# A change to a kernel

A Trainium2 kernel in raw Bass. Each change is traced through the code before it is run; then its result is given, and at the end why.

## The inputs

From the reference program:

~~~python
D_MODEL = 1024
BATCH = 1
SEQ = 256
DEPTH = 2
HEAD_DIM = 64
ROPE_DIM = HEAD_DIM // 4
ROPE_THETA = 500000.0
NORM_EPS = 1e-6
NEG = -1e30
BAND_BLOCK = 128
MAX_POS_OFFSET = 4096
NSA_HEADS = D_MODEL // HEAD_DIM
NSA_KV_HEADS = 4
NSA_GROUP = NSA_HEADS // NSA_KV_HEADS
CMP_BLOCK = 32
CMP_STRIDE = 16
CMP_HIDDEN = 4 * HEAD_DIM
SEL_BLOCK = 64
SEL_TOPN = 8
FORCE_SCORE = 1e4
WIN = 512
NSA_Q_CHUNK = 64
NSA_IN = NSA_HEADS * HEAD_DIM + 6 * NSA_KV_HEADS * HEAD_DIM + 3 * NSA_HEADS
DIL_PATTERNS = ((128, 1), (512, 4), (2048, 16))
N_DIL = len(DIL_PATTERNS)
DIL_HEADS = D_MODEL // HEAD_DIM
DIL_IN = N_DIL * 3 * DIL_HEADS * HEAD_DIM
D_FF = ((8 * D_MODEL + 3 * 256 - 1) // (3 * 256)) * 256
N_NSA_LAYERS = (DEPTH + 1) // 2
N_DIL_LAYERS = DEPTH // 2
kernel_name = 'hybrid_nsa_dilated_swiglu_trunk'
_drawn_inputs = setup_inputs
def setup_inputs(seed: int = 0) -> dict:
    key = jax.random.key(seed)
    ks = jax.random.split(key, 20)
    f32 = jnp.float32
    def nrm(k, shape, fan_in):
        return jax.random.normal(k, shape, f32) * (fan_in ** -0.5)
    def gain(k, shape):
        return 1.0 + 0.02 * jax.random.normal(k, shape, f32)
    nA, nB = N_NSA_LAYERS, N_DIL_LAYERS
    x = jax.random.normal(ks[0], (BATCH, SEQ, D_MODEL), f32)
    positions = (jax.random.randint(ks[1], (BATCH, 1), 0, MAX_POS_OFFSET, jnp.int32)
                 + jnp.arange(SEQ, dtype=jnp.int32)[None, :])
    return {
        'x': x,
        'positions': positions,
        'norm_mix_pre': gain(ks[2], (DEPTH, D_MODEL)),
        'norm_mix_post': gain(ks[3], (DEPTH, D_MODEL)),
        'norm_ffn_pre': gain(ks[4], (DEPTH, D_MODEL)),
        'norm_ffn_post': gain(ks[5], (DEPTH, D_MODEL)),
        'ffn_w_gu': nrm(ks[6], (DEPTH, D_MODEL, 2 * D_FF), D_MODEL),
        'ffn_w_down': nrm(ks[7], (DEPTH, D_FF, D_MODEL), D_FF),
        'nsa_w_in': nrm(ks[8], (nA, D_MODEL, NSA_IN), D_MODEL),
        'nsa_cmp_pos': 0.1 * jax.random.normal(ks[9], (nA, CMP_BLOCK, HEAD_DIM), f32),
        'nsa_cmp_wk1': nrm(ks[10], (nA, CMP_BLOCK * HEAD_DIM, CMP_HIDDEN), CMP_BLOCK * HEAD_DIM),
        'nsa_cmp_wk2': nrm(ks[11], (nA, CMP_HIDDEN, HEAD_DIM), CMP_HIDDEN),
        'nsa_cmp_wv1': nrm(ks[12], (nA, CMP_BLOCK * HEAD_DIM, CMP_HIDDEN), CMP_BLOCK * HEAD_DIM),
        'nsa_cmp_wv2': nrm(ks[13], (nA, CMP_HIDDEN, HEAD_DIM), CMP_HIDDEN),
        'nsa_w_o': nrm(ks[14], (nA, NSA_HEADS * HEAD_DIM, D_MODEL), NSA_HEADS * HEAD_DIM),
        'dil_w_in': nrm(ks[15], (nB, D_MODEL, DIL_IN), D_MODEL),
        'dil_w_o': nrm(ks[16], (nB, DIL_HEADS * HEAD_DIM, D_MODEL), DIL_HEADS * HEAD_DIM),
    }
def setup_inputs(seed=0):
    import zlib
    import numpy as np
    out = dict(_drawn_inputs(seed))
    spreads = {}
    factors = {'norm_ffn_post': 3.511}
    for name, (base, spread) in spreads.items():
        noise = np.random.default_rng([zlib.crc32(name.encode()), seed]).standard_normal(out[name].shape)
        drawn = base * np.exp(spread * noise) if base else spread * noise
        out[name] = __import__('jax').numpy.asarray(drawn.astype(out[name].dtype))
    for name, factor in factors.items():
        out[name] = (out[name] * factor).astype(out[name].dtype)
    return out
~~~

## The kernel

This version passes the check below. Parts that the changes do not touch are left out, as marked.

~~~python
from contextlib import ExitStack
import numpy as np
import concourse.bass as bass
from concourse import mybir
ALU = mybir.AluOpType
ACT = mybir.ActivationFunctionType
AX = mybir.AxisListType.X
F32 = mybir.dt.float32
F32R = mybir.dt.float32r
BF16 = mybir.dt.bfloat16
I32 = mybir.dt.int32
P = 128
D = 1024
S = 256
MT = S // P
KT = D // P
DH = 64
H = D // DH
HK = 4
G = H // HK
FF = 2816
FJ = FF // 256
EPS = 1e-6
NEG = -1e30
SCALE = DH ** -0.5
ROT = DH // 4
THETA = 500000.0
CMP, STRIDE = 32, 16
# ... lines 29 to 39 left out
FFN_PIECES = 3 * FJ
N_DIL = N_FFN0 + FFN_PIECES
N_DILO = N_DIL + 36
# ... lines 43 to 48 stand in the diff
    if g == 0:
        return qk + [(V01, 0), (V2, 0)]
    return [(V01, 0)] + [(V2, 0)] * (g == 2) + qk
class Tile:
    def __init__(self, e, g, chunk, kind, pat, m, qk_no):
        self.e, self.g, self.chunk, self.kind, self.pat, self.m, self.qk_no = e, g, chunk, kind, pat, m, qk_no
def dil_tiles():
    tiles, chunk, qk_no = [], 0, 0
    for g in range(DIL_G):
# ... lines 58 to 61 left out
        for i, m in order:
            kind, pat = kinds[i]
# ... lines 64 to 67 left out
TILES = dil_tiles()
# ... lines 69 to 75 left out
class Piece:
# ... lines 77 to 81 left out
    def slot(self):
# ... lines 83 to 89 left out
        for first in (N_FFN0, N_FFN1):
# ... lines 91 to 99 left out
def view(t, off, dims, p0=0, n=P):
    width = int(np.prod(t.shape[1:]))
    return bass.AP(t, p0 * width + off, [[width, n]] + [list(d) for d in dims])
def build(nc, x, positions, norm_mix_pre, norm_mix_post, norm_ffn_pre, norm_ffn_post, ffn_w_gu,
# ... lines 104 to 106 left out
    with ctx:
        place = [(int(nc.sbuf_base) + 31) // 32 * 32]
        def sb(name, shape, dt=F32, at=None):
            size = int(np.prod(shape[1:])) * mybir.dt.size(dt)
            if at is None:
                at = place[0]
                place[0] = (at + size + 31) // 32 * 32
            assert at + size <= nc.sbuf_usable_end, name
            return nc.alloc_sbuf_tensor_at(name, shape, dt, offset=at)
# ... lines 116 to 125 left out
        h = sb("h", [P, MT, D])
        at_tmp = zone(MT * D * 4)
# ... lines 128 to 135 stand in the diff
        w2v = sb("w2v", [P, 2, DH], at=at_gp + 1024)
        hid_k = sb("hid_k", [P, 2, 64], at=at_gp + 1536)
        e_hid = sb("e_hid", [P, 256], at=at_gp + 2048)
        gates_t = sb("gates_t", [48, S], at=at_gp + 2048)
        hid_r = sb("hid_r", [P, 256], at=at_gp + 3072)
        rows = [sb("rows_mix", [16, P], at=at_gp + 3072), sb("rows_rest", [32, P], at=at_gp + 3584)]
        at_a = zone(45056)
# ... lines 143 to 149 left out
        k_both = sb("k_both", [P, 2, HK, S], at=at_a + 20480)
        v_nsa = sb("v_nsa", [P, 2, MT, HK * DH], at=at_a + 28672)
        vc_bd = sb("vc_bd", [64, HK, G * DH], at=at_a + 32768)
        pc_t = sb("pc_t", [64, 2 * HK, P], at=at_a + 36864)
# ... lines 154 to 163 stand in the diff
        h_rows = nc.dram_tensor("h_rows", (S, D), F32, kind="Internal").ap()
        at_s = zone(10240)
# ... lines 166 to 168 left out
        end_lo = sb("end_lo", [P, 512], F32R, at=at_s + 6144)
        stage_rot = sb("stage_rot", [P, MT, 512], at=at_s)
# ... lines 171 to 181 stand in the diff
        cos2 = sb("cos2", [P, MT, ROT])
        sin2 = sb("sin2", [P, MT, ROT])
# ... lines 184 to 187 left out
        rs = sb("rs", [P, MT])
        rs_post = sb("rs_post", [P, MT])
# ... lines 190 to 195 stand in the diff
        mx_c = sb("mx_c", [P, MT, H])
        l_c = sb("l_c", [P, MT, H])
        pos_i = sb("pos_i", [P, MT], I32, at=at_a + 8192)
        pos_f = sb("pos_f", [P, MT], at=at_a + 8256)
# ... lines 200 to 204 left out
        ps = ctx.enter_context(nc.psum_tensor("ps", [P, 8, 512], F32))
        def bank(b, off=0, n=512):
            return ps[:, b, off:off + n]
# ... lines 208 to 226 left out
        def qk_slot(g, pat):
            return (3 * g + pat) % 4
        OT_BANK, PT_BANK = 7, 6
        def score_bank(w):
            return 4 + w % 2
        def ot_home(kt):
            return (ot_hi_s, ot_lo_s, kt) if kt < 6 else (xt_hi, xt_lo, kt)
        def dil_unit(i):
# ... lines 235 to 243 stand in the diff
        hi_ready, lo_ready, piece_used = sem("hi_ready"), sem("lo_ready"), sem("piece_used")
# ... lines 245 to 258 left out
        h_ready = [[sem(f"h_ready{b}_{half}") for half in range(2)] for b in range(5)]
# ... lines 260 to 265 stand in the diff
        xt_ready = [sem(f"xt_ready{b}") for b in range(4)]
        proj_done = [sem(f"proj_done{i}") for i in range(2)]
        proj_out = [sem(f"proj_out{i}") for i in range(2)]
# ... lines 269 to 281 left out
        scores = [sem(f"scores{i}") for i in range(2)]
# ... lines 283 to 286 left out
        pt_out = [sem(f"pt_out{i}") for i in range(2)]
# ... lines 288 to 298 left out
        def _(sp):
            def load(pc, *parts):
                for k, (src, c, dims) in enumerate(parts):
                    if pc.n0 >= RING and k == 0:
                        sp.wait_ge(piece_used, pc.n0 - RING + 1)
                    sp.dma_start(view(w_raw, pc.slot * PIECE + c, dims), src)\
                      .then_inc(raw_loaded[pc.slot][k], 16)
# ... lines 306 to 324 left out
            def cmp_w1(pc, half):
                sp.wait_ge(piece_used, pc.n0 - RING + 1)
                for k, (w, dst) in enumerate(((nsa_cmp_wk1, w1_k), (nsa_cmp_wv1, w_raw))):
                    wv = w[0].rearrange("(k p) c -> p k c", p=P)
                    sp.dma_start(view(dst, pc.slot * PIECE, [[256, 8], [1, 256]]),
                                 wv[:, 8 * half:8 * half + 8, :]).then_inc(raw_loaded[pc.slot][k], 16)
# ... lines 331 to 338 left out
            def ffn_loads(n0, layer):
# ... lines 340 to 347 left out
                def step(pc, j):
# ... lines 349 to 381 left out
        def _(pool):
            done = [0]
            def link(ins):
                done[0] += 1
# ... lines 386 to 393 stand in the diff
                ins = pool.memset(inv_f[:, i:i + 1], f)
            ins.then_inc(rope_ready, 1)
            link(pool.memset(mask_nsa[:, :], 0.0))
            pool.affine_select(out=mask_nsa[:, P:2 * P], in_=mask_nsa[:, P:2 * P], compare_op=ALU.is_ge,
                               fill=-NEG, base=0, pattern=[[-1, P]], channel_multiplier=1)\
                .then_inc(masks_ready, 1)
            for t, good, bad in ((mask_c, 0.0, NEG), (valid_c, 1.0, 0.0)):
                link(pool.memset(t[:, :, :], good))
                pool.affine_select(out=t[:, :, :], in_=t[:, :, :], compare_op=ALU.is_ge, fill=bad,
                                   base=-(CMP - 1), pattern=[[P, MT], [-STRIDE, 16]],
                                   channel_multiplier=1).then_inc(masks_ready, 1)
            link(pool.memset(kc_bd[:, :, :], 0.0))
            link(pool.memset(bd_mask[:, :], 1.0))
            link(pool.affine_select(out=bd_mask[:, :], in_=bd_mask[:, :], compare_op=ALU.is_ge, fill=0.0,
                                    base=0, pattern=[[-16, G]], channel_multiplier=1))
            pool.affine_select(out=bd_mask[:, :], in_=bd_mask[:, :], compare_op=ALU.is_ge, fill=0.0,
                               base=15, pattern=[[16, G]], channel_multiplier=-1).then_inc(masks_ready, 1)
# ... lines 411 to 414 left out
                    .then_inc(gp_loaded[b - 1], 16)
# ... lines 416 to 435 stand in the diff
                pool.wait_ge(h_ready[b][1], MT)
# ... lines 437 to 445 left out
        def _(act):
            def split(n, halves=(0, 1)):
# ... lines 448 to 451 left out
                for k in halves:
                    act.wait_ge(raw_loaded[n.slot][k], n.loaded())
                    if k == 0 and n.woven:
                        act.wait_ge(raw_loaded[n.slot][1], n.loaded())
# ... lines 456 to 458 left out
            def xt_out(b, m, half, gain):
                act.wait_ge(xt_psum[b], 2 * m + half + 1)
                for k in range(4):
                    kt = 4 * half + k
                    src, dst = xt_views(b, m, half, kt, xt_hi)
# ... lines 464 to 466 left out
            def square(b, src, total, done, value):
# ... lines 468 to 471 left out
                dst = tmp[:, k % 2, :] if b == 0 else junk_nsa[k % 2][:, :] if b == 1 else junk[:, k % 2, :]
                act.activation(dst[:, 0:src.shape[-1]], src, ACT.Square,
                               accum_out=ssq[:, total:total + 1]).then_inc(done, 1)
# ... lines 475 to 547 left out
            act.activation(gates_t[:, :], ps[0:48, 3, 0:256], ACT.Copy).then_inc(gate_copied, 1)
# ... lines 549 to 551 left out
            for m in range(MT):
                ins = act.activation(gates[:, m, :], bank(3, 256 + 48 * m, 48), ACT.Copy,
                                     scale=rs[:, m:m + 1])
            ins.then_inc(gate_exp, 1)
            act.wait_ge(gate_exp, 1)
            act.activation(gates[:, :, :], gates[:, :, :], ACT.Exp, scale=-1.0).then_inc(gate_exp, 1)
# ... lines 558 to 567 left out
            def cmp_exp(r):
                act.wait_ge(sc_ready, r + 1)
                p = p_cmp[:, :, 8 * r:8 * r + 8, :]
                act.activation(p, p, ACT.Exp, scale=SCALE).then_inc(pc_exp, 1)
            def cmp_turned(r):
                act.wait_ge(pct_psum, r + 1)
                act.activation(pc_t[:, 4 * r:4 * r + 4, :],
                               view(ps, (2 + r) * 512, [[P, 4], [1, P]], n=64), ACT.Copy).then_inc(pct_out, 1)
            def hid_less():
                act.wait_ge(hid_sum, 1)
                act.activation(e_hid[:, :], bank(3, 0, 256), ACT.Exp, scale=-1.0).then_inc(hid_exp, 1)
# ... lines 579 to 585 left out
            def exp_nsa(w, n):
# ... lines 587 to 590 left out
                for br in range(2):
                    p = t[:, at, br * n:(br + 1) * n]
                    ins = act.activation(p, p, ACT.Exp, bias=mn[:, w % 8, br:br + 1], scale=-1.0,
                                         accum_out=l_u[:, w % 8, br:br + 1])
                ins.then_inc(expd[0], 1)
            def exp_unit(w):
# ... lines 597 to 603 stand in the diff
                act.wait_ge(pt_psum[0], k + 1)
                act.activation(p_t2[:, k % 2, :], bank(PT_BANK), ACT.Copy).then_inc(pt_out[0], 1)
            def ot_hi_nsa(g, j0=0, j1=4):
                r, cols = g // 2, slice(g % 2 * P, g % 2 * P + P)
# ... lines 608 to 745 left out
            h_squares(1, 0)
# ... lines 747 to 784 stand in the diff
            def dil_attend(s):
# ... lines 786 to 859 left out
        def _(dve):
            done = [0]
            def link(ins):
                done[0] += 1
                ins.then_inc(dve_step, 1)
                dve.wait_ge(dve_step, done[0])
# ... lines 866 to 988 left out
            def hid_silu():
# ... lines 990 to 992 left out
                dve.tensor_tensor(hid_r[:, :], bank(3, 0, 256), e_hid[:, :], ALU.mult).then_inc(hid_ready, 1)
# ... lines 994 to 1024 left out
            def mask_part(dst, w, c, n, mask, least):
                return dve.tensor_tensor_reduce(out=dst, in0=bank(score_bank(w), c, n), in1=mask, scale=1.0,
                                                scalar=INF, op0=ALU.add, op1=ALU.min, accum_out=least)
            def mask_pair_nsa(s):
                n = P * (pair_nsa(s)[1] + 1)
                for w in (2 * s, 2 * s + 1):
                    dve.wait_ge(scores[0], w + 1)
# ... lines 1032 to 1038 left out
            def norm_nsa(s):
# ... lines 1040 to 1044 left out
                link(dve.tensor_tensor(r_pair, r_pair, view(gates, m * 48 + H + 8 * r + 2 * j, [[1, 2], [H, 2]]),
                                       ALU.mult))
                t, p_at = probs_of_nsa(2 * s)
                p = view(t, p_at * 512, [[512, 2], [n, 2], [1, n]])
                dve.tensor_tensor(p, p, view(rl, at * 2, [[2, 2], [1, 2], [0, n]]), ALU.mult).then_inc(normed[0], 1)
# ... lines 1050 to 1056 stand in the diff
                dve.wait_ge(ot_hi[0], g + 1 + (j0 > 0))
                dve.tensor_tensor(xt_lo[:, 4 * r + j0:4 * r + j1, cols],
                                  bank(OT_BANK).rearrange("p (a t) -> p a t", a=4)[:, j0:j1, :],
                                  xt_hi[:, 4 * r + j0:4 * r + j1, cols].bitcast(F32), ALU.subtract)\
# ... lines 1061 to 1138 left out
            def ffn(layer, n0):
                def hs_step(j, m):
                    dve.wait_ge(silu_done[layer], ffn_order(j, m) + 1)
                    dve.scalar_tensor_tensor(hs[:, m, :], bank(gu_bank(j, m), 256, 256), rs[:, m:m + 1],
                                             silu[:, m, :], ALU.mult, ALU.mult).then_inc(hs_ready[layer], 1)
# ... lines 1144 to 1149 left out
                def step(j, nx):
# ... lines 1151 to 1189 left out
                ht_out(j, 1)
                if layer == 0:
# ... lines 1192 to 1197 stand in the diff
            norm_nsa(15)
            split(17, (1,))
# ... lines 1200 to 1207 left out
            split(19, (0,))
            add_post(1, 1)
# ... lines 1210 to 1215 stand in the diff
                at, table = x.qk_no % 2 * 512, x.m * ROT
                x16 = view(stage_dil, at, [[DH, 8], [1, ROT]])
                dve.wait_ge(proj_out[1], x.e + 1)
                dve.tensor_tensor(rope_a[:, :, :], x16, view(cos2, table, [[0, 8], [1, ROT]]), ALU.mult)
# ... lines 1220 to 1224 left out
                dve.wait_ge(rope_parts, x.qk_no + 1)
                dve.tensor_tensor(x16, rope_a[:, :, :], rope_b[:, :, :], ALU.add).then_inc(roped[1], 1)
                dve.wait_ge(roped[1], x.qk_no + 1)
            def dil_mask(g, t):
                for w in pair_units(g, t):
# ... lines 1230 to 1236 stand in the diff
            def dil_ot_lo(g, c=0, n=S):
                dve.wait_ge(ot_hi[1], g + 1 + c // P)
# ... lines 1239 to 1264 left out
            for e in range(4, LAST_E):
                k = 2 * TILES[e].chunk + TILES[e].m
                dil_rope(TILES[e - 1])
# ... lines 1268 to 1274 stand in the diff
                dil_attend(2 * e + 1, False)
# ... lines 1276 to 1310 left out
            ffn(1, N_FFN1)
        @block.tensor
        def _(pe):
            owed = [0]
            def mm(o, s, m, start, stop):
                ins = pe.matmul(o, s, m, start=start, stop=stop)
                if owed[0]:
                    owed[0] -= 1
                    ins.then_inc(piece_used, 1)
# ... lines 1320 to 1326 stand in the diff
                    return None
                return ins
            def three(o, s_hi, s_lo, m_hi, m_lo, start, stop):
# ... lines 1330 to 1336 stand in the diff
                    if need:
                        need(half)
                    p = pc + half
                    for u in range(4):
# ... lines 1341 to 1348 stand in the diff
                        if last:
                            ins.then_inc(piece_used, 1)
                    elif done is not None or half_done is not None:
                        ins.then_inc(half_done if done is None else done, 1)
                        owed[0] = int(last)
                    elif last:
                        ins.then_inc(piece_used, 1)
            def xt_turn(b, m, half, src):
                for k in range(4):
                    kt = 4 * half + k
                    ins = turn(xt_bank(b, m, half), k, src[:, m, kt * P:(kt + 1) * P])
# ... lines 1360 to 1366 stand in the diff
            pe.transpose(bank(2, 0, 16), rows[0][:, :], ident[0:16, 0:16]).then_inc(rows_t, 1)
# ... lines 1368 to 1371 left out
            def turn_rest():
                turn_x(1)
                pe.wait_ge(rows_loaded[1], 32)
                pe.transpose(bank(2, 16, 32), rows[1][:, :], ident[0:32, 0:32]).then_inc(rows_t, 1)
            turn_x(0)
            idle_turns(22)
            def nsa_gemm(e, n, mid=None):
                if e >= 2:
                    pe.wait_ge(proj_out[0], e - 1)
                m = e % 2
                need = (lambda half: pe.wait_ge(xt_ready[0], 2 * m + half + 1)) if e < 2 else None
                gemm(m, m, Piece(n), m == 0, m == 1, done=proj_done[0], need=need,
                     mid=mid)
            def turn_cmp(m, banks):
                pe.wait_ge(proj_out[0], m + 1)
# ... lines 1387 to 1401 left out
            def compress():
                for kt in range(16):
# ... lines 1404 to 1407 left out
                    for kv, w1 in enumerate((w1_k, w_raw)):
                        if kt % 8 == 0:
                            pe.wait_ge(raw_loaded[p.slot][kv], p.loaded())
# ... lines 1411 to 1419 left out
            turn_cmp(1, (5, 6))
# ... lines 1421 to 1427 stand in the diff
            for m in range(MT):
                ins = pe.transpose(bank(3, 256 + 48 * m, 48), gates_t[:, m * P:(m + 1) * P], ident[0:48, 0:48])
# ... lines 1430 to 1441 left out
            def q_part(e, kts):
                n, m = (N_Q0, N_Q1)[e // 8], e % 2
                for kt in kts:
                    p, u = Piece(n + kt // 4), kt % 4
                    if kt == 0:
                        pe.wait_ge(proj_out[0], e - 1)
# ... lines 1448 to 1451 left out
                    cols = slice(m * P, (m + 1) * P)
# ... lines 1453 to 1455 left out
                    if kt == KT - 1:
                        ins.then_inc(proj_done[0], 1)
# ... lines 1458 to 1485 left out
            def cmp_turn(r):
                pe.wait_ge(pc_ready, r + 1)
                for k in range(4):
# ... lines 1489 to 1495 stand in the diff
                n = P * (m + 1)
                if s:
                    pe.wait_ge(masked[0], 2 * s)
                for odd in range(2):
                    hd, rows = 8 * r + 2 * j + odd, slice(DH * odd, DH * odd + DH)
                    pe.matmul(bank(score_bank(odd), 0, 2 * n), q_t[rows, hd // 2, m * P:(m + 1) * P],
                              k_both[rows, :, hd // G, 0:n], start=True, stop=True).then_inc(scores[0], 1)
            def probs_nsa(s, odd):
                m, k = pair_nsa(s)[1], turns_nsa(s) + odd
                pe.wait_ge(normed[0], s + 1)
                if k:
                    pe.wait_ge(pt_out[0], k)
# ... lines 1508 to 1512 left out
            def values_nsa(s):
# ... lines 1514 to 1519 left out
                pe.wait_ge(pt_out[0], k + m + 1)
# ... lines 1521 to 1536 left out
            def o_part(b, n, m, c, kts, need):
                for kt in kts:
# ... lines 1539 to 1541 left out
                    hi, lo, at = need(m, kt)
                    cols = slice(m * P, (m + 1) * P)
# ... lines 1544 to 1551 left out
            def o_nsa(m, c, *kts):
                def need(m, kt):
# ... lines 1554 to 1690 left out
            def ffn(layer, n0):
# ... lines 1692 to 1699 left out
                def down(j, m, pc, first=False, last=False, mid=None):
# ... lines 1701 to 1704 left out
                    for i in range(4):
                        k, n = (i % 2, i // 2) if last else (i // 2, i % 2)
                        c = k * D + 512 * n
                        cols = slice(k * S + m * P, k * S + (m + 1) * P)
# ... lines 1709 to 1719 left out
                def step(j, pc):
# ... lines 1721 to 1724 left out
                def need(m):
                    return lambda half: pe.wait_ge(xt_ready[b], 2 * m + half + 1)
                def turn_h():
                    for half in range(2):
                        pe.wait_ge(h_ready[b][half], 2)
                        pe.wait_ge(xt_ready[b], 1 + half)
# ... lines 1731 to 1733 left out
                pe.wait_ge(xt_ready[b], 3)
# ... lines 1735 to 1744 left out
                j, pc, end = FJ - 1, Piece(n0 + 3 * FJ - 4), Piece(n0 + FFN_PIECES - 1)
# ... lines 1746 to 1756 left out
            def turn_rs():
                pe.wait_ge(rs_ready[2], 2)
                for m in range(MT):
                    for par in range(2):
# ... lines 1761 to 1771 stand in the diff
                pe.wait_ge(roped[1], x.qk_no + 1)
                if x.qk_no >= 2:
                    pe.wait_ge(turn_out[1], x.qk_no - 1)
# ... lines 1775 to 1799 stand in the diff
                (m, hp), ws = dil_unit(t), pair_units(g, t)
                if t == 0 and g:
# ... lines 1802 to 1814 stand in the diff
                for g, t in pairs_at(s, 2):
# ... lines 1816 to 1824 left out
            def need(m):
                return lambda half: pe.wait_ge(xt_ready[2], 2 * m + half + 1)
            def between(e):
                def mid():
# ... lines 1829 to 1839 left out
            dil_gemm(TILES[3], None)
            dil_turn(TILES[2])
            turn_rs()
            for e in range(4, LAST_E):
# ... lines 1844 to 1849 stand in the diff
                def need(m, kt):
                    if kt % 2 == 0:
# ... lines 1852 to 1912 left out
~~~

## The check

Each version is built for the chip and then run in the instruction-level simulator with its race detector on. The run must end, and the outputs must be finite and agree with the reference within bounds. A version can fail by a data race, a semaphore race, a deadlock, NaN or inf, wrong values, a read of memory that it has not written, or a refusal by the build. The simulator fills memory that was never written with NaN and refuses most reads of bytes that still belong to an earlier tile.

## Change 1, to the kernel above

~~~diff
--- before.py
+++ after.py
@@ -43,6 +43,7 @@
 N_FFN1 = N_DILO + 4
 N_END = N_FFN1 + FFN_PIECES
 DIL_G = 4
+DIL_N = 384
 QK, V01, V2 = "qk", "v01", "v2"
 def dil_chunks(g):
     qk = [(QK, p) for p in range(3)]
@@ -128,8 +129,8 @@
         tmp = sb("tmp", [P, MT, D], at=at_tmp)
         probs = sb("probs", [P, 4, 512], at=at_tmp)
         pair = sb("pair", [P, 2, HK, S], at=at_tmp)
-        xt_hi = sb("xt_hi", [P, KT, S], F32R)
-        xt_lo = sb("xt_lo", [P, KT, S], F32R)
+        xt_hi = sb("xt_hi", [P, KT, S + 2], F32R)
+        xt_lo = sb("xt_lo", [P, KT, S + 2], F32R)
         at_gp = zone(D * 4)
         g_post = sb("g_post", [P, D], at=at_gp)
         w2k = sb("w2k", [P, 2, 2, DH], at=at_gp)
@@ -154,10 +155,10 @@
         junk_nsa = [sb("junk_nsa0", [P, D], at=at_a + 8192), sb("junk_nsa1", [P, D], at=at_a + 40960)]
         stage_nsa = sb("stage_nsa", [P, MT, 512], at=at_a + 40960)
         qk_t = sb("qk_t", [P, 4, 4, S], at=at_a)
-        v01 = sb("v01", [P, 2, 2, MT, 4 * DH], at=at_a + 16384)
-        v2 = sb("v2", [P, 3, MT, 4 * DH], at=at_a + 24576)
-        ot_hi_s = sb("ot_hi_s", [P, 6, S], F32R, at=at_a + 30720)
-        ot_lo_s = sb("ot_lo_s", [P, 6, S], F32R, at=at_a + 36864)
+        v0 = sb("v0", [P, 2, MT, 4 * DH], at=at_a + 16384)
+        v12 = sb("v12", [P, 3, MT, 2, 4 * DH], at=at_a + 20480)
+        ot_hi_s = sb("ot_hi_s", [P, 6, S], F32R, at=at_a + 32768)
+        ot_lo_s = sb("ot_lo_s", [P, 6, S], F32R, at=at_a + 38912)
         silu = sb("silu", [P, MT, 256], at=at_a)
         hs = sb("hs", [P, MT, 256], at=at_a + 2048)
         junk = sb("junk", [P, 2, D], at=at_a + 4096)
@@ -171,11 +172,11 @@
         stage_dil = sb("stage_dil", [P, 2, 512], at=at_s)
         p_t2 = sb("p_t2", [P, 2, 512], at=at_s + 4096)
         at_m = zone(2048)
-        mask_dil = sb("mask_dil", [P, MT, 512], BF16, at=at_m)
+        mask_dil = sb("mask_dil", [P, MT, DIL_N], BF16, at=at_m)
         hid_v = sb("hid_v", [P, 2 * HK, G, 16], at=at_m)
         p_cmp = sb("p_cmp", [P, MT, H, 16], at=at_m)
         mask_nsa = sb("mask_nsa", [P, 2 * P], BF16)
-        ident = sb("ident", [P, P])
+        ident = sb("ident", [P, P + 1])
         mask_c = sb("mask_c", [P, MT, 16])
         valid_c = sb("valid_c", [P, MT, 16])
         bd_mask = sb("bd_mask", [64, G])
@@ -190,6 +191,8 @@
         ssq = sb("ssq", [P, 3 * MT])
         nt = sb("nt", [P, 6])
         rs_perm = sb("rs_perm", [P, MT])
+        rs_v = sb("rs_v", [P, 2, 2, MT])
+        of_class = sb("of_class", [P, 2])
         mn = sb("mn", [P, 8, 2])
         l_u = sb("l_u", [P, 8, 2])
         rl = sb("rl", [P, 8, 2])
@@ -235,9 +238,12 @@
             return i // 2, i % 2
         def ot_dst(g, lo, c, n):
             t = ot_home(2 * g)
-            return view(t[lo], t[2] * S + c, [[S, 2], [1, n]])
+            pitch = t[lo].shape[-1]
+            return view(t[lo], t[2] * pitch + c, [[pitch, 2], [1, n]])
         def ot_src(c, n):
             return view(ps, OT_BANK * 512 + c, [[S, 2], [1, n]])
+        def mixes_until(e):
+            return sum(x.kind == V2 or (x.kind == V01 and x.g % 2 == 1) for x in TILES[:e + 1])
         def sem(name):
             return ctx.enter_context(nc.semaphore(name))
         raw_loaded = [[sem(f"raw_loaded{i}_{k}") for k in range(2)] for i in range(RING)]
@@ -260,6 +266,7 @@
         h_saved, h_permuted = sem("h_saved"), sem("h_permuted")
         sq_h = [sem(f"sq_h{b}") for b in range(4)]
         rs_ready = [sem(f"rs_ready{b}") for b in range(4)]
+        v_mixed, xt_padded, rs_wrapped = sem("v_mixed"), sem("xt_padded"), sem("rs_wrapped")
         rs_turned, rs_perm_ready = sem("rs_turned"), sem("rs_perm_ready")
         xt_psum = [sem(f"xt_psum{b}") for b in range(4)]
         xt_hi_ready = [sem(f"xt_hi_ready{b}") for b in range(4)]
@@ -386,8 +393,9 @@
                 ins.then_inc(pool_step, 1)
                 pool.wait_ge(pool_step, done[0])
             link(pool.memset(ident[:, :], 0.0))
-            pool.affine_select(out=ident[:, :], in_=ident[:, :], compare_op=ALU.not_equal, fill=1.0,
+            pool.affine_select(out=ident[:, 0:P], in_=ident[:, 0:P], compare_op=ALU.not_equal, fill=1.0,
                                base=0, pattern=[[-1, P]], channel_multiplier=1).then_inc(ident_ready, 1)
+            pool.memset(ident[0:1, P:P + 1], 1.0)
             pool.memset(gw_raw[:, :, 48:P], 0.0).then_inc(gate_zero, 1)
             for i in range(ROT // 2):
                 f = float(np.float32(THETA) ** np.float32(-2.0 * i / ROT))
@@ -416,20 +424,28 @@
             pool.wait_ge(kc_sum, 1)
             post_gain(1, norm_mix_post, 0)
             pool.wait_ge(pct_psum, 2)
-            link(pool.memset(mask_dil[:, :, 0:256], 0.0))
-            link(pool.memset(mask_dil[:, :, 256:512], -NEG))
-            for m in range(MT):
-                p0 = mask_dil[:, m, 0:256].rearrange("p (b q) -> p b q", b=2)
-                link(pool.affine_select(out=p0, in_=p0, compare_op=ALU.is_ge, fill=-NEG,
-                                        base=m, pattern=[[-1, 2], [-2, P]], channel_multiplier=2))
-                link(pool.affine_select(out=p0, in_=p0, compare_op=ALU.is_ge, fill=-NEG,
-                                        base=128 - m, pattern=[[1, 2], [2, P]], channel_multiplier=-2))
-            for c, step in ((256, 2), (384, 8)):
-                pd = mask_dil[:, 0, c:c + P]
-                for d in range(0, P, step):
-                    link(pool.affine_select(out=pd, in_=pd, compare_op=ALU.not_equal, fill=0.0,
-                                            base=-d, pattern=[[-1, P]], channel_multiplier=1))
-            link(pool.tensor_copy(mask_dil[:, 1, 256:512], mask_dil[:, 0, 256:512]))
+            link(pool.memset(mask_dil[:, :, :], 0.0))
+            for cls in range(2):
+                rows = slice(64 * cls, 64 * cls + 64)
+                for m in range(MT):
+                    p0 = mask_dil[rows, m, 0:256].rearrange("p (b q) -> p b q", b=2)
+                    link(pool.affine_select(out=p0, in_=p0, compare_op=ALU.is_ge, fill=-NEG,
+                                            base=m + 2 * cls, pattern=[[-1, 2], [-2, P]], channel_multiplier=4))
+                    link(pool.affine_select(out=p0, in_=p0, compare_op=ALU.is_ge, fill=-NEG,
+                                            base=128 - m - 2 * cls, pattern=[[1, 2], [2, P]], channel_multiplier=-4))
+                p1 = mask_dil[rows, 0, 256 + cls:DIL_N:2]
+                p2 = mask_dil[rows, 0, 257 - cls:DIL_N:2]
+                link(pool.affine_select(out=p1, in_=p1, compare_op=ALU.is_ge, fill=-NEG,
+                                        base=0, pattern=[[-1, 64]], channel_multiplier=1))
+                link(pool.memset(p2, -NEG))
+                for d in range(0, 64, 4):
+                    link(pool.affine_select(out=p2, in_=p2, compare_op=ALU.not_equal, fill=0.0,
+                                            base=cls - 1 - d, pattern=[[-1, 64]], channel_multiplier=1))
+                    if cls == 0:
+                        last = mask_dil[rows, 0, DIL_N - 1:DIL_N]
+                        link(pool.affine_select(out=last, in_=last, compare_op=ALU.not_equal, fill=0.0,
+                                                base=-d, pattern=[[-1, 1]], channel_multiplier=1))
+            link(pool.tensor_copy(mask_dil[:, 1, 256:DIL_N], mask_dil[:, 0, 256:DIL_N]))
             pool.sem_inc(dilmask_ready, 1)
             nexts = {1: (norm_ffn_post, 0), 2: (norm_mix_post, 1), 3: (norm_ffn_post, 1)}
             for b in range(1, 4):
@@ -597,7 +613,7 @@
                 act.wait_ge(masked[1], w + 1)
                 if w >= 4:
                     act.wait_ge(normed[1], w - 3)
-                p = probs[:, w % 4, :]
+                p = probs[:, w % 4, 0:DIL_N]
                 act.activation(p, p, ACT.Exp, bias=mn[:, w % 4, 0:1], scale=-1.0,
                                accum_out=l_u[:, w % 4, 0:1]).then_inc(expd[1], 1)
             def pt_out_nsa(k):
@@ -747,38 +763,47 @@
             ffn(0, N_FFN0)
             def dil_evac(x):
                 act.wait_ge(proj_done[1], x.e + 1)
-                b = bank(x.e % 2)
+                b = x.e % 2
                 if x.kind == QK:
                     if x.e in (0, 2):
                         act.wait_ge(rs_ready[2], x.m + 1)
-                    ins = act.activation(stage_dil[:, x.qk_no % 2, :], b, ACT.Copy, scale=rs[:, x.m:x.m + 1])
+                    ins = act.activation(stage_dil[:, x.qk_no % 2, :], bank(b), ACT.Copy, scale=rs[:, x.m:x.m + 1])
+                elif x.kind == V01:
+                    if x.g == 0 and x.m == 0:
+                        act.wait_ge(rs_perm_ready, 2)
+                    ins = act.activation(v0[:, x.g % 2, x.m, :], bank(b, 0, 256), ACT.Copy,
+                                         scale=rs_perm[:, x.m:x.m + 1])
+                    if x.g % 2 == 0:
+                        for cls in range(2):
+                            ins = act.activation(v12[:, x.g % 3, x.m, cls, :], bank(b, 256, 256), ACT.Copy,
+                                                 scale=rs_v[:, 0, cls, x.m:x.m + 1])
                 else:
-                    if x.g == 0 and x.kind == V01 and x.m == 0:
-                        act.wait_ge(rs_perm_ready, 1)
-                    dst = view(v01, ((x.g % 2) * 2 * MT + x.m) * 256, [[MT * 256, 2], [1, 256]]) \
-                        if x.kind == V01 else \
-                        view(v2, (x.g % 3 * MT + x.m) * 256, [[MT * 256, 2], [1, 256]]) if x.g == 0 else None
-                    b2 = b.rearrange("p (a c) -> p a c", a=2)
-                    if dst is not None:
-                        ins = act.activation(dst, b2, ACT.Copy, scale=rs_perm[:, x.m:x.m + 1])
-                    else:
-                        for k, slot in enumerate((2, 0)):
-                            ins = act.activation(v2[:, slot, x.m, :], b2[:, k, :], ACT.Copy,
-                                                 scale=rs_perm[:, x.m:x.m + 1])
+                    for cls in range(2):
+                        ins = act.activation(v12[:, (x.g + 1) % 3, x.m, cls, :], bank(b, 256, 256), ACT.Copy,
+                                             scale=rs_v[:, 1, cls, x.m:x.m + 1])
                 ins.then_inc(proj_out[1], 1)
             def dil_turn_out(x):
                 if x.kind != QK:
                     return
                 act.wait_ge(turned[1], x.qk_no + 1)
-                for t, scale in enumerate((-SCALE, 1.0)):
-                    ins = act.activation(view(qk_t, (qk_slot(x.g, x.pat) * 4 + 2 * t) * S + x.m * 64,
-                                              [[S, 2], [P, 2], [1, 64]]),
-                                         view(ps, (2 + x.qk_no % 2) * 512 + 2 * P * t, [[P, 2], [1, 2], [2, 64]]),
-                                         ACT.Copy, scale=scale)
+                at = qk_slot(x.g, x.pat) * 4 * S
+                src = (2 + x.qk_no % 2) * 512
+                for hp in range(2):
+                    act.activation(view(qk_t, at + hp * S + 32 * x.m, [[P, 2], [64, 2], [1, 32]]),
+                                   view(ps, src + P * hp, [[1, 2], [2, 2], [4, 32]]), ACT.Copy, scale=-SCALE)
+                at, src = at + 2 * S, src + 2 * P
+                if x.pat == 2 and x.m == 0:
+                    act.activation(view(qk_t, at + P - 1, [[S, 2], [P, 2], [1, 1]]),
+                                   view(ps, src, [[P, 2], [1, 2], [2, 1]]), ACT.Copy)
+                    ins = act.activation(view(qk_t, at, [[S, 2], [P, 2], [1, 63]]),
+                                         view(ps, src + 2, [[P, 2], [1, 2], [2, 63]]), ACT.Copy)
+                else:
+                    ins = act.activation(view(qk_t, at + x.m * 64 - (x.pat == 2), [[S, 2], [P, 2], [1, 64]]),
+                                         view(ps, src, [[P, 2], [1, 2], [2, 64]]), ACT.Copy)
                 ins.then_inc(turn_out[1], 1)
             def dil_pt_out(w):
                 act.wait_ge(pt_psum[1], w + 1)
-                act.activation(p_t2[:, w % 2, :], bank(PT_BANK), ACT.Copy).then_inc(pt_out[1], 1)
+                act.activation(p_t2[:, w % 2, 0:DIL_N], bank(PT_BANK, 0, DIL_N), ACT.Copy).then_inc(pt_out[1], 1)
             def dil_ot_hi(g, c=0, n=S):
                 act.wait_ge(pv_done[1], g + 1 + c // P)
                 act.activation(ot_dst(g, 0, c, n), ot_src(c, n), ACT.Copy).then_inc(ot_hi[1], 1)
@@ -1050,7 +1075,7 @@
             def norm_unit(w):
                 dve.wait_ge(expd[1], w + 1)
                 link(dve.reciprocal(rl[:, w % 4, 0:1], l_u[:, w % 4, 0:1]))
-                p = probs[:, w % 4, :]
+                p = probs[:, w % 4, 0:DIL_N]
                 dve.tensor_scalar(p, p, rl[:, w % 4, 0:1], None, ALU.mult).then_inc(normed[1], 1)
             def ot_lo_nsa(g, j0=0, j1=4):
                 r, cols = g // 2, slice(g % 2 * P, g % 2 * P + P)
@@ -1192,6 +1217,9 @@
                     xt_lo_out(2, 0, 0, 1)
                     xt_lo_out(2, 0, 1, 1)
                     h_rs(2, 0)
+                    dve.wait_ge(xt_ready[2], 2)
+                    dve.tensor_copy(xt_hi[:, :, S:S + 2], xt_hi[:, :, 0:2])
+                    dve.tensor_copy(xt_lo[:, :, S:S + 2], xt_lo[:, :, 0:2]).then_inc(xt_padded, 1)
                 gain_post(2 + 2 * layer, 1)
                 add_post(2 + 2 * layer, 1)
                 split(n0 + FFN_PIECES + 2)
@@ -1210,6 +1238,19 @@
             split(19, (1,))
             h_rs(1, 0)
             ffn(0, N_FFN0)
+            def mix(x):
+                if mixes_until(x.e) == mixes_until(x.e - 1):
+                    return
+                c, k = (256, 0) if x.kind == V01 else (0, 1)
+                if x.kind == V01:
+                    dve.wait_ge(proj_done[1], x.e + 1)
+                else:
+                    dve.wait_ge(proj_out[1], x.e + 1)
+                for cls in range(2):
+                    v = v12[:, x.g % 3, x.m, cls, :]
+                    ins = dve.scalar_tensor_tensor(v, bank(x.e % 2, c, 256), rs_v[:, k, cls, x.m:x.m + 1], v,
+                                                   ALU.mult, ALU.add)
+                ins.then_inc(v_mixed, 1)
             def dil_rope(x):
                 if x.kind != QK:
                     return
@@ -1230,7 +1271,8 @@
                     dve.wait_ge(scores[1], w + 1)
                     if w >= 4:
                         dve.wait_ge(pt_psum[1], w - 3)
-                    mask_part(probs[:, w % 4, :], w, 0, 512, mask_dil[:, dil_unit(t)[0], :], mn[:, w % 4, 0:1])\
+                    mask_part(probs[:, w % 4, 0:DIL_N], w, 0, DIL_N, mask_dil[:, dil_unit(t)[0], :],
+                              mn[:, w % 4, 0:1])\
                         .then_inc(masked[1], 1)
             def dil_norm(g, t, odd):
                 norm_unit(pair_units(g, t)[odd])
@@ -1268,7 +1310,17 @@
                 if e == 4:
                     dve.wait_ge(rs_turned, 1)
                     dve.tensor_copy(rs_perm[:, :], bank(7, 0, MT)).then_inc(rs_perm_ready, 1)
+                    for cls in range(2):
+                        link(dve.tensor_reduce(of_class[:, cls:cls + 1], view(ident, cls, [[2, 64]]), AX, ALU.add))
+                    dve.wait_ge(rs_wrapped, 1)
+                    for cls in range(2):
+                        dve.tensor_scalar(rs_v[:, 0, cls, :], bank(7, 0, MT), of_class[:, cls:cls + 1], None, ALU.mult)
+                        ins = dve.tensor_scalar(rs_v[:, 1, cls, :], bank(7, MT, MT), of_class[:, 1 - cls:2 - cls], None,
+                                                ALU.mult)
+                    ins.then_inc(rs_perm_ready, 1)
+                    dve.wait_ge(rs_perm_ready, 2)
                     dve.wait_ge(dilmask_ready, 1)
+                mix(TILES[e - 1])
                 dil_attend(2 * e, False)
                 split(n + k, (0,))
                 dil_attend(2 * e, True)
@@ -1320,7 +1372,7 @@
                     return None
                 return ins
             def turn(b, k, src, n=P):
-                ins = pe.transpose(ps[0:n, b, P * k:P * k + P], src, ident[:, :])
+                ins = pe.transpose(ps[0:n, b, P * k:P * k + P], src, ident[:, 0:P])
                 if owed[0]:
                     owed[0] -= 1
                     ins.then_inc(piece_used, 1)
@@ -1330,7 +1382,7 @@
                 mm(o, s_hi, m_hi, start, False)
                 mm(o, s_hi, m_lo, False, False)
                 return mm(o, s_lo, m_hi, False, stop)
-            def gemm(b, m, pc, first, last, done=None, mid=None, need=None, by_parity=False, half_done=None):
+            def gemm(b, m, pc, first, last, done=None, mid=None, need=None, cols=None, half_done=None):
                 for half in range(2):
                     if half and mid:
                         mid()
@@ -1341,8 +1393,8 @@
                         if first and u % 2 == 0:
                             pe.wait_ge(lo_ready, p.halves(u // 2 + 1))
                         kt, c = 4 * half + u, 512 * u
-                        cols = slice(m, S, 2) if by_parity else slice(m * P, (m + 1) * P)
-                        ins = three(bank(b), xt_hi[:, kt, cols], xt_lo[:, kt, cols],
+                        at = cols or slice(m * P, (m + 1) * P)
+                        ins = three(bank(b), xt_hi[:, kt, at], xt_lo[:, kt, at],
                                     w_hi[:, p.slot, c:c + 512], w_lo[:, p.slot, c:c + 512],
                                     kt == 0, kt == KT - 1)
                     if half == 0:
@@ -1360,7 +1412,7 @@
                 ins.then_inc(xt_psum[b], 1)
             def idle_turns(n):
                 for k in range(n):
-                    pe.transpose(bank(3, 0, P), ident[:, :], ident[:, :])
+                    pe.transpose(bank(3, 0, P), ident[:, 0:P], ident[:, 0:P])
             pe.wait_ge(ident_ready, 1)
             idle_turns(18)
             pe.wait_ge(rows_loaded[0], 16)
@@ -1421,7 +1473,7 @@
             pe.wait_ge(gw_ready, 1)
             for kt in range(KT):
                 ins = three(bank(3, 0, 256), gw_hi[:, kt, :], gw_lo[:, kt, :],
-                            xt_hi[:, kt, :], xt_lo[:, kt, :], kt == 0, kt == KT - 1)
+                            xt_hi[:, kt, 0:S], xt_lo[:, kt, 0:S], kt == 0, kt == KT - 1)
             ins.then_inc(gate_sum, 1)
             nsa_gemm(3, N_SEL)
             pe.wait_ge(gate_copied, 1)
@@ -1489,7 +1541,7 @@
                     hk, m = 2 * r + k // 2, k % 2
                     ins = pe.transpose(ps[0:64, 2 + r, P * k:P * k + P],
                                        p_cmp[:, m, G * hk:G * hk + G, :].rearrange("p a c -> p (a c)"),
-                                       ident[:, :])
+                                       ident[:, 0:P])
                 ins.then_inc(pct_psum, 1)
             def scores_nsa(s):
                 r, m, j = pair_nsa(s)
@@ -1761,11 +1813,20 @@
                         ins = pe.matmul(ps[64 * m:64 * m + 64, 7, par:par + 1],
                                         view(ident, par, [[2, 64]]), rs[:, m:m + 1], start=True, stop=True)
                 ins.then_inc(rs_turned, 1)
+            def wrap_rs():
+                pe.wait_ge(rs_perm_ready, 1)
+                pe.matmul(bank(7, MT, MT), ident[:, 1:P + 1], rs_perm[:, :], start=True, stop=True)\
+                  .then_inc(rs_wrapped, 1)
             def dil_gemm(x, mid, need=None):
                 if x.e >= 2:
                     pe.wait_ge(proj_out[1], x.e - 1)
+                if x.e >= 2 and mixes_until(x.e - 2):
+                    pe.wait_ge(v_mixed, mixes_until(x.e - 2))
+                if x.kind == V2:
+                    pe.wait_ge(xt_padded, 1)
                 gemm(x.e % 2, x.m, Piece(N_DIL + 2 * x.chunk), x.m == 0, x.m == 1, done=proj_done[1],
-                     by_parity=x.kind != QK, need=need, mid=mid)
+                     cols={QK: None, V01: slice(x.m, S, 2), V2: slice(x.m + 2, S + 2, 2)}[x.kind],
+                     need=need, mid=mid)
             def dil_turn(x):
                 if x.kind != QK:
                     return
@@ -1775,25 +1836,30 @@
                 for k in range(4):
                     ins = turn(2 + x.qk_no % 2, k, stage_dil[:, x.qk_no % 2, P * k:P * k + P])
                 ins.then_inc(turned[1], 1)
-            def head(g, pat, t, j, c, n):
-                return view(qk_t, (qk_slot(g, pat) * 4 + 2 * t + j // 2) * S + c, [[1, n]],
+            def head(g, pat, t, j, c, n, step=1):
+                return view(qk_t, (qk_slot(g, pat) * 4 + 2 * t + j // 2) * S + c, [[step, n]],
                             p0=DH * (j % 2), n=DH)
             def dil_scores(g, t):
                 (m, hp), ws = dil_unit(t), pair_units(g, t)
                 if ws[0] >= 2:
                     pe.wait_ge(masked[1], ws[0])
-                for pat, c, k0, n in ((0, 0, 0, S), (1, 256, m * P, P), (2, 384, m * P, P)):
-                    for odd, w in enumerate(ws):
-                        j = 2 * hp + odd
-                        ins = mm(bank(score_bank(w), c, n), head(g, pat, 0, j, m * P, P),
-                                 head(g, pat, 1, j, k0, n), True, True)
-                        if pat == 2:
-                            ins.then_inc(scores[1], 1)
+                for odd, w in enumerate(ws):
+                    j = 2 * hp + odd
+                    mm(bank(score_bank(w), 0, S), head(g, 0, 0, j, m * P, P), head(g, 0, 1, j, 0, S), True, True)
+                for pat in (1, 2):
+                    for cls in range(2):
+                        for odd, w in enumerate(ws):
+                            j, c = 2 * hp + odd, cls if pat == 1 else 1 - cls
+                            ins = mm(ps[64 * cls:64 * cls + 64, score_bank(w), 256 + c:DIL_N:2],
+                                     head(g, pat, 0, j, m * P + 64 * cls, 64), head(g, pat, 1, j, m * P + c, 64, 2),
+                                     True, True)
+                            if pat == 2 and cls:
+                                ins.then_inc(scores[1], 1)
             def dil_turn_probs(w):
                 pe.wait_ge(normed[1], w + 1)
                 if w >= 1:
                     pe.wait_ge(pt_out[1], w)
-                for k in range(4):
+                for k in range(3):
                     ins = turn(PT_BANK, k, probs[:, w % 4, P * k:P * k + P])
                 ins.then_inc(pt_psum[1], 1)
             def dil_pv(g, t):
@@ -1802,13 +1868,16 @@
                     pe.wait_ge(ot_ready[1], g)
                 pe.wait_ge(pt_out[1], ws[1] + 1)
                 c = OT_BANK * 512 + hp * S + m * P
-                for k, (pat, mk) in enumerate(((0, 0), (0, 1), (1, m), (2, m))):
+                for mk in range(MT):
                     for odd, w in enumerate(ws):
-                        j = 2 * hp + odd
-                        v = v01[:, g % 2, pat, mk, j * DH:(j + 1) * DH] if pat < 2 else \
-                            v2[:, g % 3, mk, j * DH:(j + 1) * DH]
-                        ins = mm(view(ps, c, [[1, P]], p0=DH * odd, n=DH), v,
-                                 p_t2[:, w % 2, P * k:P * k + P], k == 0, k == 3)
+                        at = (2 * hp + odd) * DH
+                        mm(view(ps, c, [[1, 2], [2, 64]], p0=DH * odd, n=DH), v0[:, g % 2, mk, at:at + DH],
+                           p_t2[:, w % 2, P * mk:P * mk + P], mk == 0, False)
+                for cls in range(2):
+                    for odd, w in enumerate(ws):
+                        at = (2 * hp + odd) * DH
+                        ins = mm(view(ps, c + cls, [[2, 64]], p0=DH * odd, n=DH), v12[:, g % 3, m, cls, at:at + DH],
+                                 p_t2[:, w % 2, 256 + 64 * cls:320 + 64 * cls], False, True)
                 if t == 3 or (g, t) == (3, 1):
                     ins.then_inc(pv_done[1], 1)
             def dil_attend(s):
@@ -1844,6 +1913,7 @@
                 dil_attend(2 * e)
                 dil_gemm(TILES[e], between(e))
                 if e == 4:
+                    wrap_rs()
                     dil_turn(TILES[3])
             n = N_DILO
             def o_dil(m, c, kts):
~~~

### Trace

1. Hunks in order.
 - `DIL_N = 384`: new width of a dilated score row.
 - `xt_hi`/`xt_lo`: pitch becomes S+2.
 - At `at_a`: `v0`, `v12` replace `v01`, `v2`; `ot_hi_s`/`ot_lo_s` move.
 - `mask_dil` narrows, `ident` gains a column; `rs_v`, `of_class` are new.
 - `ot_dst` uses the true pitch; `mixes_until` is added.
 - Semaphores `v_mixed`, `xt_padded`, `rs_wrapped`.
 - Pool: extra ident element, new masks.
 - ACT: `exp_unit`, `dil_evac`, `dil_turn_out`, `dil_pt_out`.
 - DVE: `norm_unit`, padding, `mix`, `dil_mask`, the `e == 4` block.
 - PE: `turn`, `gemm(cols=)`, `wrap_rs`, `dil_gemm` waits, `dil_scores`, three probability turns, `dil_pv`.

2. Do the overlays fit? `v0` is 2·2·256·4 = 4096 bytes, 16384 to 20480. `v12` is 3·2·2·256·4 = 12288, to 32768. Each ot tensor is 6144: to 38912, then 45056, exactly the zone. `mask_dil` takes 1536 of 2048 bytes. Growth elsewhere is about 250 bytes.

3. Who writes the new ident element? `link(pool.memset(ident...))` completes, then `pool.memset(ident[0:1, P:P + 1], 1.0)` runs without its own increment. Row 0 belongs to one Q7 core, which takes its work in order, so any later Pool completion covers it. The reader is `wrap_rs`, after `rs_perm_ready`, long after DVE used Pool's later masks. The early transposes read only `0:P`, so bytes are disjoint.

4. Padding: `dve.wait_ge(xt_ready[2], 2)` covers both halves of m = 0, hence tokens 0 and 1 for every kt. The two copies fill S and S+1; the second increments `xt_padded`, and V2 gemms wait for it. `slice(x.m + 2, S + 2, 2)` gives m = 0 tokens 2, 4, ..., 254, 256, the last being token 0: 128 columns.

5. Row scales. `rs_perm[i, m]` belongs to token 2i+m. `wrap_rs` uses `ident[:, 1:P + 1]`: output i takes row i+1, output 127 takes row 0. That matches V2. `of_class[:, cls]` sums ident columns of parity cls, one exactly on partitions of that parity. It is linked before the scales read it. Bank 7 is written by PE only after the DVE copy incremented `rs_perm_ready`, and DVE reads it again only after `rs_wrapped`.

6. Could `rs_wrapped` deadlock? DVE waits in iteration 4 before `split(n + k, (0,))`; PE issues `wrap_rs` after gemm 4. If gemm 4 needed that split, both would stop. `n` is left out. Gemm 4 (m = 0) consumes both pieces of its chunk, and each iteration splits one piece by `k = 2*chunk + m`; so the splitting has to run ahead by at least a piece, else iteration 5 would never start in the passing version; likely it runs ahead by a chunk or more, so that gemm 4 does not need that split. The rope of `TILES[3]` precedes the block.

7. Query and key order. Q: destination `r*128 + c*64 + 32m + i` takes token `128m + r + 2c + 4i`. So row 64c+i' is token 4i'+2c+r. K for pat 2: m = 0 index 0 goes to 127, indices 1..63 to 0..62; m = 1 goes to 63..126. That is index−1 modulo 128, matching V2.

8. Scores: pat 1, cls 0 writes columns 256, 258, ..., 382, keys 0, 2, ..., 126; pat 2, cls 0 writes 257, ..., 383, rotated keys 1, ..., 127, indices 2, ..., 126, 0. For cls 1 parities swap. All 128 columns get written. Output starts at partition 0 or 64, legal. Row tile 0 uses bank 4 and row tile 64 bank 5, so different row tiles do not meet in one bank. Every score matmul has start and stop; a later start clears bits, not data, as the Trainium skill's PSUM page states.

9. Masks: pat 0 evaluates 4p + 2cls + m − b − 2q, the token distance, if the channel index counts from the slice's first partition, which nothing printed contradicts. Pat 2, cls 0: zero where p − n − 1 = d, and key n stands for n+1, correct; column 383 stands for key 0 and `last` handles p = d. For cls 1, p − n = d. Steps of 4 are 16 tokens. Correct.

10. Values: pat 0 starts all 128 columns via `[[1, 2], [2, 64]]`, turning class order into parity order; the class matmuls add at `c + cls`, step 2. Bits are set there, so they accumulate. `p_t2` columns 256+64cls match `v12[..., cls, :]`.

11. Are `v12` contents complete? g = 0: V01 (e = 6, 7) ACT writes slot 0; V2 (e = 8, 9) ACT writes slot 1 from columns 256.., DVE adds columns 0.. into slot 0. g = 1: V01 (e = 10, 11) DVE adds columns 256.. into slot 1. For e = 10, `proj_done` ≥ 11 implies PE saw `proj_out` ≥ 9, so ACT's e = 8 write has landed. g = 2 and 3 use slots 2 and 0. No SBUF race between the two engines here.

12. Who reads the PSUM bank meanwhile? Take e = 10, g = 1, bank 0. ACT: `act.wait_ge(proj_done[1], x.e + 1)`, then reads `bank(b, 0, 256)` into `v0`. DVE, in `mix`: `dve.wait_ge(proj_done[1], x.e + 1)`, then reads `bank(x.e % 2, 256, 256)`. Both are released by the same matmul, both span 128 partitions of bank 0. Does any line order them? DVE signals `v_mixed`, waited on by PE in `dil_gemm`; ACT signals `proj_out`, which DVE awaits only in the V2 branch. `mix(TILES[10])` follows `dil_rope(TILES[10])`, which returns for V01. No printed wait orders the pair. The Trainium skill's PSUM page says two different engines on one bank and quadrant at once collide, reads against reads and disjoint columns included. The same pair recurs at e = 11 and in both V01 tiles of g = 3.

13. The V2 branch waits for `proj_out[1], x.e + 1`, so ACT's read is over there. That branch is ordered; only odd-group V01 is exposed.

14. Bank reuse: gemm e waits `proj_out` e−1 and `v_mixed` ≥ `mixes_until(e - 2)`; the DVE mix of e−2 is issued in iteration e−1. Counts agree: e = 10 waits 1, e = 11 waits 2. Whether every `dil_pv` follows the mix rests on `pairs_at`, left out.

15. Weighing: geometry, masks, scales and space agree. The concrete fault is step 12: ACT and DVE reading one PSUM bank with nothing between them, both started by the same increment. Forecast: a PSUM bank conflict reported as a race; a pass remains possible if the detector ignores two reads.

Verdict before the run: it fails with a data race (chance of passing: 30 in 100).

### Result

The version failed with a data race.

~~~text
PsumBankConflict: PSUM bank conflict (core 0): Activation READ(ps) and the earlier DVE READ(ps) both use PSUM bank 0, partitions 0-31, and nothing orders them: the earlier instruction is DVE instruction #633 and engine Activation is only synchronized with DVE instructions through #625.
Prior Instruction I-3261 : DVE TensorScalarPtr out=[dt.float32@v12_84_set+1280:[[3072, 128], [1, 256]]] in=[dt.float32@ps_set+256:[[4096, 128], [1, 256]], dt.float32@rs_v_116_set+2:[[8, 128], [1, 1]], dt.float32@v12_84_set+1280:[[3072, 128], [1, 256]]] op0=AluOpType.mult reverse0=False op1=AluOpType.add reverse1=False apply_transpose=False is_tensor_scalar_addr=False is_scalar_tensor_tensor=True is_tensor_tensor_scan=False negate_second_output=False  update:S[v_mixed]++1
Current Instruction I-1499 : ACT Activation wait:S[proj_done1]>=11 out=[dt.float32@v0_83_set+512:[[1024, 128], [1, 256]]] in=[dt.float32@ps_set:[[4096, 128], [1, 256]], 0, dt.float32@rs_perm_115_set:[[2, 128], [1, 1]], 0] func=ActivationFunctionType.Copy  update:S[proj_out1]++1
~~~

## Why change 1 failed

Another version passed the same check. Against the failing version:

~~~diff
--- before.py
+++ after.py
@@ -1242,10 +1242,7 @@
                 if mixes_until(x.e) == mixes_until(x.e - 1):
                     return
                 c, k = (256, 0) if x.kind == V01 else (0, 1)
-                if x.kind == V01:
-                    dve.wait_ge(proj_done[1], x.e + 1)
-                else:
-                    dve.wait_ge(proj_out[1], x.e + 1)
+                dve.wait_ge(proj_out[1], x.e + 1)
                 for cls in range(2):
                     v = v12[:, x.g % 3, x.m, cls, :]
                     ins = dve.scalar_tensor_tensor(v, bank(x.e % 2, c, 256), rs_v[:, k, cls, x.m:x.m + 1], v,
@@ -1364,8 +1361,8 @@
         @block.tensor
         def _(pe):
             owed = [0]
-            def mm(o, s, m, start, stop):
-                ins = pe.matmul(o, s, m, start=start, stop=stop)
+            def mm(o, s, m, start, stop, **kw):
+                ins = pe.matmul(o, s, m, start=start, stop=stop, **kw)
                 if owed[0]:
                     owed[0] -= 1
                     ins.then_inc(piece_used, 1)
@@ -1872,12 +1869,12 @@
                     for odd, w in enumerate(ws):
                         at = (2 * hp + odd) * DH
                         mm(view(ps, c, [[1, 2], [2, 64]], p0=DH * odd, n=DH), v0[:, g % 2, mk, at:at + DH],
-                           p_t2[:, w % 2, P * mk:P * mk + P], mk == 0, False)
+                           p_t2[:, w % 2, P * mk:P * mk + P], mk == 0, False, skip_group_check=True)
                 for cls in range(2):
                     for odd, w in enumerate(ws):
                         at = (2 * hp + odd) * DH
                         ins = mm(view(ps, c + cls, [[2, 64]], p0=DH * odd, n=DH), v12[:, g % 3, m, cls, at:at + DH],
-                                 p_t2[:, w % 2, 256 + 64 * cls:320 + 64 * cls], False, True)
+                                 p_t2[:, w % 2, 256 + 64 * cls:320 + 64 * cls], False, True, skip_group_check=True)
                 if t == 3 or (g, t) == (3, 1):
                     ins.then_inc(pv_done[1], 1)
             def dil_attend(s):
~~~

The message names tile e = 10, a V01 tile of g = 1 with m = 0. The ACT instruction waits `S[proj_done1]>=11`, reads bank 0 from column 0 and writes `v0+512`. The DVE one reads `ps+256` with `rs_v+2` and writes `v12+1280`, which is slot 1, m = 0, cls = 1.

In `mix`, the V01 branch waits `dve.wait_ge(proj_done[1], x.e + 1)`. In `dil_evac`, ACT waits `act.wait_ge(proj_done[1], x.e + 1)`. One gemm releases both, both read `bank(0)` over 128 partitions, and neither waits for the other. Different columns do not help: the PSUM page of the Trainium skill has any two engines on one bank and quadrant at once collide, reads against reads and disjoint columns included. The message applies the same rule.

The repair makes the wait `dve.wait_ge(proj_out[1], x.e + 1)` in both branches. For odd g, ACT's `v0` copy is its only read of the tile and carries that increment, so DVE reads after it. That is a cure. The `skip_group_check=True` additions touch `dil_pv`, not this pair; whether the failing version needed them is not run.

A chip is exposed where the two reads overlap in time: the page measured error status 1004 and mostly wrong data for colliding readers.

The trace in hindsight. Step 12 decided it and names the reported pair, e = 10 on bank 0, which the message confirms.

One phrase there is false: "`proj_out`, which DVE awaits only in the V2 branch". `dil_rope` also has `dve.wait_ge(proj_out[1], x.e + 1)`, but returns for V01 tiles, so the conclusion holds.

Step 6 leaned on left-out lines for `n` and the splitting, and step 14 on `pairs_at`. Step 8 leaned on `pair_units`, whose definition is not printed. The run reached e = 10, so the block at `e == 4` did not hang; the passing version keeps these parts. Step 10 did not consider the group check that `skip_group_check=True` names in the repair for those matmuls.

To carry over. When a change lets a second engine read a PSUM bank that another engine already evacuates, check that one waits for the other's finished read, since a shared wait on the producing matmul orders neither and disjoint columns do not excuse it.
